# A change to a kernel

A Trainium2 kernel in raw Bass. Each change is traced through the code before it is run; then its result is given, and at the end why.

## The inputs

From the reference program:

~~~python
D_MODEL = 1024
BATCH = 1
SEQ = 1024
DEPTH = 2
CHUNK = 64
Q_BLOCK = 128
EPS = 1e-6
A_HEADS = D_MODEL // 128
A_HEAD_DIM = 64
A_V_DIM = 2 * A_HEAD_DIM
B_HEAD_DIM = 64
B_Q_HEADS = D_MODEL // B_HEAD_DIM
B_KV_HEADS = 4
B_GROUP = B_Q_HEADS // B_KV_HEADS
WINDOW = 128
WINDOW_CHUNKS = WINDOW // CHUNK
D_FF = 4 * D_MODEL
N_A = (DEPTH + 1) // 2
N_B = DEPTH - N_A
kernel_name = "yoco_diffattn_swa_sink_alibi_trunk"
_drawn_inputs = setup_inputs
def setup_inputs(seed: int = 0) -> dict:
    key = jax.random.key(seed)
    ks = jax.random.split(key, 24)
    f32 = jnp.float32
    res_scale = (2.0 * DEPTH) ** -0.5
    def nrm(k, shape, scale):
        return jax.random.normal(k, shape, f32) * scale
    def gain(k, shape):
        return 1.0 + 0.05 * jax.random.normal(k, shape, f32)
    a_qkv_out = 2 * A_HEADS * 2 * A_HEAD_DIM + A_HEADS * A_V_DIM
    return {
        "x": jax.random.normal(ks[0], (BATCH, SEQ, D_MODEL), f32),
        "attn_norm_g": gain(ks[1], (DEPTH, D_MODEL)),
        "mlp_norm_g": gain(ks[2], (DEPTH, D_MODEL)),
        "a_w_qkv": nrm(ks[3], (N_A, D_MODEL, a_qkv_out), D_MODEL ** -0.5),
        "a_q_norm_g": gain(ks[4], (N_A, A_HEAD_DIM)),
        "a_k_norm_g": gain(ks[5], (N_A, A_HEAD_DIM)),
        "a_lambda_q1": nrm(ks[6], (N_A, A_HEAD_DIM), 0.1),
        "a_lambda_k1": nrm(ks[7], (N_A, A_HEAD_DIM), 0.1),
        "a_lambda_q2": nrm(ks[8], (N_A, A_HEAD_DIM), 0.1),
        "a_lambda_k2": nrm(ks[9], (N_A, A_HEAD_DIM), 0.1),
        "a_subln_g": gain(ks[10], (N_A, A_V_DIM)),
        "a_w_o": nrm(ks[11], (N_A, A_HEADS * A_V_DIM, D_MODEL), (A_HEADS * A_V_DIM) ** -0.5 * res_scale),
        "kv_norm_g": gain(ks[12], (D_MODEL,)),
        "w_kv": nrm(ks[13], (D_MODEL, 2 * B_KV_HEADS * B_HEAD_DIM), D_MODEL ** -0.5),
        "kv_k_norm_g": gain(ks[14], (B_HEAD_DIM,)),
        "b_w_q": nrm(ks[15], (N_B, D_MODEL, B_Q_HEADS * B_HEAD_DIM), D_MODEL ** -0.5),
        "b_q_norm_g": gain(ks[16], (N_B, B_HEAD_DIM)),
        "b_sinks": nrm(ks[17], (N_B, B_Q_HEADS), 1.0),
        "b_w_o": nrm(ks[18], (N_B, B_Q_HEADS * B_HEAD_DIM, D_MODEL), (B_Q_HEADS * B_HEAD_DIM) ** -0.5 * res_scale),
        "mlp_w_up": nrm(ks[19], (DEPTH, D_MODEL, D_FF), D_MODEL ** -0.5),
        "mlp_w_down": nrm(ks[20], (DEPTH, D_FF, D_MODEL), D_FF ** -0.5 * res_scale),
    }
def setup_inputs(seed=0):
    import zlib
    import numpy as np
    out = dict(_drawn_inputs(seed))
    spreads = {}
    factors = {'a_q_norm_g': 3.183,
     'a_k_norm_g': 2.784,
     'a_lambda_q1': 5.37,
     'a_lambda_k2': 8.0,
     'kv_norm_g': 7.11,
     'kv_k_norm_g': 8.0,
     'b_q_norm_g': 8.0,
     'b_sinks': 8.0}
    for name, (base, spread) in spreads.items():
        noise = np.random.default_rng([zlib.crc32(name.encode()), seed]).standard_normal(out[name].shape)
        drawn = base * np.exp(spread * noise) if base else spread * noise
        out[name] = __import__('jax').numpy.asarray(drawn.astype(out[name].dtype))
    for name, factor in factors.items():
        out[name] = (out[name] * factor).astype(out[name].dtype)
    return out
~~~

## The kernel

This version passes the check below. Parts that the changes do not touch are left out, as marked.

~~~python
from contextlib import ExitStack
import concourse.bass as bass
import numpy as np
from concourse import mybir
ALU = mybir.AluOpType
ACT = mybir.ActivationFunctionType
F32 = mybir.dt.float32
F32R = mybir.dt.float32r
I32 = mybir.dt.int32
AX_X = mybir.AxisListType.X
P = 128
D = 1024
S = 1024
KC = D // P
NB = S // P
HALF = 512
NH = 8
HD = 64
KVH = 4
GRP = 4
CH = 64
FF = 4096
EPS = 1e-6
LAM0 = 0.2
QUARTERS = 4
SEG = KC + QUARTERS * 2 * KC
MASK = -1e30
LOWEST = -3.0e38
O_STEP = 3
CONSTS = 19
def lag_banks(s):
    return s // 4 + 1
def plan_a(first_use, attn, tail, qkv):
    uses = {}
    n = first_use
    for s in range(NB):
        if (s == 0 and tail) or (s > 0 and attn):
            for i in range(lag_banks((s - 1) % NB)):
                uses["lag", s, i] = n
                n += 1
        if s % 2 == 0 and (attn if s == 0 else qkv):
            uses["pair", s] = n
            n += 1
        if s == O_STEP and tail:
            for i in range(2):
                uses["o", i] = n
                n += 1
    return uses, n
def plan_b(first0, first1, steps, has_lag):
    uses = {}
# ... lines 51 to 62 left out
def trunk(nc, io):
    ctx = ExitStack()
    with ctx:
        def sb(name, shape, dt=F32, scope=ctx):
            return scope.enter_context(nc.sbuf_tensor(name, shape, dt))
        def sem(name):
            return ctx.enter_context(nc.semaphore(name))
        ident = sb("ident", [P, P])
# ... lines 71 to 81 left out
        slopes = sb("slopes", [P, NH + 16])
        k_gain = sb("k_gain", [P, NH])
        msq = sb("msq", [P, NB])
        row_r = sb("row_r", [P, NB])
        chain_v = sb("chain_v", [P, 8])
        chain_s = sb("chain_s", [P, NB * KVH], I32)
        chain_t = sb("chain_t", [P, 2, NB])
        chain_p = sb("chain_p", [P, 2, NB * KVH])
        chain_o = sb("chain_o", [P, NB])
        chain_q = sb("chain_q", [P, 8])
        stat_m = sb("stat_m", [P, 8])
        xT = sb("xT", [P, KC, S])
        oT = None
        base = ExitStack()
        scope_d = ExitStack()
        a_hi = sb("a_hi", [P, KC, S], F32R, scope_d)
        a_lo = sb("a_lo", [P, KC, S], F32R, scope_d)
        scope_d2 = ExitStack()
        b_hi = sb("b_hi", [P, KC, S], F32R, scope_d2)
# ... lines 101 to 133 left out
        scope_a = ExitStack()
# ... lines 135 to 139 left out
        kT_hi = [sb(f"kT_hi{i}", [P, S], F32R, scope_a) for i in range(2)]
        kT_lo = [sb(f"kT_lo{i}", [P, S], F32R, scope_a) for i in range(2)]
        qT_hi = sb("qT_hi", [P, S], F32R, scope_a)
        qT_lo = sb("qT_lo", [P, S], F32R, scope_a)
        dist_a = sb("dist_a", [P, S], F32, scope_a)
        p0 = [sb(f"p0_{i}", [P, S], F32, scope_a) for i in range(2)]
        p1 = sb("p1", [P, S], F32, scope_a)
        wT_hi = sb("wT_hi", [P, NB, P], F32R, scope_a)
        wT_lo = sb("wT_lo", [P, NB, P], F32R, scope_a)
        qk2 = sb("qk2", [P, 2, 2 * P], F32, scope_a)
        sq_a = sb("sq_a", [P, 2 * P], F32, scope_a)
        oraw = sb("oraw", [P, NB, P], F32, scope_a)
        ojunk = sb("ojunk", [P, 4, P], F32, scope_a)
        rstd_qk = sb("rstd_qk", [P, 8], F32, scope_a)
        rstd_o = sb("rstd_o", [P, NB], F32, scope_a)
        oss = sb("oss", [P, NB], F32, scope_a)
        ssum = [sb(f"ssum{i}", [P, 2, NB], F32, scope_a) for i in range(2)]
        s0sq = sb("s0sq", [P, NB], F32, scope_a)
        mx_a = sb("mx_a", [P, 2], F32, scope_a)
        nm_a = sb("nm_a", [P, 2], F32, scope_a)
        rcp_a = sb("rcp_a", [P, 1], F32, scope_a)
        coef_a = sb("coef_a", [P, 1], F32, scope_a)
        scope_a.close()
# ... lines 163 to 183 left out
        score = [ctx.enter_context(nc.psum_tensor(f"score{i}", [P, 2 * HALF], F32)) for i in range(2)]
        proj = ctx.enter_context(nc.psum_tensor("proj", [P, HALF], F32))
        trb = [ctx.enter_context(nc.psum_tensor(f"trb{i}", [P, HALF], F32)) for i in range(2)]
        pv = ctx.enter_context(nc.psum_tensor("pv", [P, HALF], F32))
        bank = [[score[i][:, HALF * h:HALF * (h + 1)] for h in range(2)] for i in range(2)]
        x_dram = nc.dram_tensor("xT_dram", [P, KC, S], F32, kind="Internal").ap()
# ... lines 190 to 197 left out
        qkv_ready, qkv_free, qkv_copied, sq_done, red_done = (
            sem("qkv_ready"), sem("qkv_free"), sem("qkv_copied"), sem("sq_done"), sem("red_done"))
        qk_rstd, qk_normed, pair_hi, kT_done = sem("qk_rstd"), sem("qk_normed"), sem("pair_hi"), sem("kT_done")
# ... lines 201 to 225 left out
        block = ctx.enter_context(nc.Block())
        def walk(eng, seg, run, before_down=None):
            first = seg * SEG
            def pairs(kind, half_start, quarter, lo, hi, **flags):
                def body(j):
                    for i in range(2):
                        run(kind, (half_start + j) * 2 + i, half_start + j, j * 2 + i, quarter, i, **flags)
                if hi - lo == 1:
                    body(lo)
                else:
                    with eng.Fori(lo, hi) as j:
                        body(j)
# ... lines 238 to 261 left out
        def chunk_of(t, c, half):
            cols = slice(HALF * half, HALF * (half + 1))
            if isinstance(c, int):
                return t[:, c, cols]
            return t[:, bass.ds(c, 1), cols].rearrange("p a n -> p (a n)")
        def one(t, c):
            return t[:, c:c + 1] if isinstance(c, int) else t[:, bass.ds(c, 1)]
        def run_heads(eng, head):
            head(-1, 1, False, False, True, True)
            head(0, 0, True, False, True, True)
            with eng.Fori(0, 2) as i:
                head(2 * i + 1, 1, True, True, True, True)
                head(2 * i + 2, 0, True, True, True, True)
            head(NH - 3, 1, True, True, True, True)
            head(NH - 2, 0, True, True, True, False)
            head(NH - 1, 1, True, True, False, False)
        def uses_a(h, attn, tail, qkv):
            if isinstance(h, int) and h == -1:
                k = 18
            elif isinstance(h, int) and h == 0:
                k = 3
            else:
                k = -1
            plan, _ = plan_a(k, attn, tail, qkv)
            return {key: (n % 2, h * 9 + n // 2, h * 18 + n) for key, n in plan.items()}
        def up_half(seg, quarter, chunk, half):
            return seg * 64 + quarter * 16 + chunk * 2 + half
        def out_index(chunk, half):
            return chunk * 2 + half
        def rsqrt_guess(dve, out, vec, n):
            v, sh = vec[:, 0:n], chain_s[:, 0:n]
            dve.drain()
            dve.tensor_scalar(sh, v.bitcast(I32), 1, None, ALU.logical_shift_right)
            dve.drain()
            return dve.tensor_scalar(out.bitcast(I32), sh, -1.0, float(0x5F3759DF), ALU.mult, ALU.add)
        def rsqrt_steps(eng, out, vec, t, n):
            v, t, half_v = vec[:, 0:n], t[:, 0, 0:n], t[:, 1, 0:n]
            eng.tensor_scalar(half_v, v, -0.5, None, ALU.mult)
            for i in range(3):
                if i:
                    eng.drain()
                eng.tensor_tensor(t, out, out, ALU.mult)
                eng.drain()
                eng.tensor_tensor(t, t, half_v, ALU.mult)
                eng.drain()
                eng.tensor_scalar(t, t, 1.5, None, ALU.add)
                eng.drain()
                last = eng.tensor_tensor(out, out, t, ALU.mult)
            return last
        def pair_of(s, par):
            if s == 0:
                return par, slice(6 * P, 8 * P)
            return 1 - par, slice((s - 2) * P, s * P)
        def score_cols(j, lo):
            first = HALF * (j % 2) + 256 * (j // 2)
            return score[0][:, first + lo:first + 256]
        def uses_b(g, lag, proj_on, which):
            if isinstance(g, int) and g == 0:
                plan, _ = plan_b(0, 0, list(which), False)
                return plan
            plan, _ = plan_b(-2, -2, list(which), True)
            return {k: (g * (8 if k[-1] == 0 else 9)) + n for k, n in plan.items()}
# ... lines 324 to 326 left out
        def _(sp):
            def col(dst, src):
                sp.dma_start(dst, src, allow_slow_non_contiguous=True).then_inc(const_in, 16)
# ... lines 330 to 345 left out
            wqkv = io["a_w_qkv"][0].rearrange("(k p) (t n) -> p k t n", p=P, t=3)
            def load_wa(hq, i):
                for t in range(3):
                    sp.dma_start(wa_raw[i][:, :, t, :],
                                 wqkv[:, 2 * i:2 * i + 2, t, bass.ds(hq * P, P)]).then_inc(wa_in[i], 16)
            for i in range(4):
                load_wa(0, i)
# ... lines 353 to 356 left out
            with sp.Fori(1, NH) as hq:
                for i in range(4):
                    sp.wait_ge(wa_lo_done, hq * 4 + (i - 3))
                    load_wa(hq, i)
            w_of = {
# ... lines 362 to 366 left out
                def load(kind, panel, chunk, quarter, slot):
                    w = w_of[kind][seg].rearrange("(k p) n -> p k n", p=P)
                    if kind == "up":
                        src = w[:, :, bass.ds((quarter * KC + chunk) * P, P)]
                    elif kind == "wo":
                        src = w[:, :, bass.ds(chunk * P, P)]
                    else:
                        src = w[:, bass.ds(quarter * KC, KC), bass.ds(chunk * P, P)]
                    if not isinstance(panel, int) or panel >= 2:
                        sp.wait_ge(w_lo_done, panel - 1)
                    sp.dma_start(w_raw[slot][:, :, :], src).then_inc(w_in[slot], 16)
# ... lines 378 to 411 left out
        def _(pool):
            pool.memset(ident[:, :], 0.0).then_inc(made, 1)
            pool.memset(ones[:, :], 1.0).then_inc(made, 1)
            for h in range(NH):
# ... lines 416 to 420 left out
                      allow_small_or_imprecise_dtypes=True).then_inc(made, 1)
            pool.wait_ge(made, 3)
            pool.affine_select(out=ident[:, :], in_=ident[:, :], compare_op=ALU.not_equal, fill=1.0, base=0,
                               pattern=[[-1, P]], channel_multiplier=1).then_inc(made2, 1)
            def norm_steps(out, vec, n):
                rsqrt_steps(pool, out, vec, chain_p, n)
                pool.drain()
            def head(h, par, attn, tail, qkv, more):
                for s in range(NB):
                    if s == 1 and tail:
                        pool.wait_ge(o_rstd, h)
                        norm_steps(rstd_o[:, :], chain_o, NB)
                        pool.tensor_tensor(oraw[:, :, :], oraw[:, :, :],
                                           rstd_o[:, :].unsqueeze(2).to_broadcast([P, NB, P]), ALU.mult)\
                            .then_inc(o_normed, 1)
                    if s % 2 == 1 and qkv:
                        pool.wait_ge(qk_rstd, h * 4 + 4 + s // 2 + 1)
                        norm_steps(rstd_qk[:, :], chain_q, 8)
                        v = qk2[:, :, :].rearrange("p a (b d) -> p (a b) d", d=HD)
                        pool.tensor_tensor(v, v, rstd_qk[:, :].unsqueeze(2).to_broadcast([P, 8, HD]), ALU.mult)\
                            .then_inc(qk_normed, 1)
            run_heads(pool, head)
            pool.wait_ge(o_rstd, NH)
            norm_steps(rstd_o[:, :], chain_o, NB)
            pool.tensor_tensor(oraw[:, :, :], oraw[:, :, :],
                               rstd_o[:, :].unsqueeze(2).to_broadcast([P, NB, P]), ALU.mult).then_inc(o_normed, 1)
            def add_square(z, half, clears):
                pool.wait_ge(x_sq, z + 1)
                pool.wait_ge(ss_added, z + (clears - 1))
                sh = ss[:, HALF * half:HALF * (half + 1)]
                pool.tensor_tensor(sh, sh, e1[half][:, :], ALU.add).then_inc(ss_added, 1)
# ... lines 452 to 478 left out
                def clear():
                    for half in range(2):
                        pool.memset(ss[:, HALF * half:HALF * (half + 1)], 0.0).then_inc(ss_added, 1)
# ... lines 482 to 498 left out
            def q_norm(t, par):
                pool.wait_ge(rstdb, t + 2)
                pool.wait_ge(pb_free, t + 2 * NB + 1)
                norm_steps(rstd_q[par][:, :], chain_b[par], GRP)
                v = qraw_b[par][:, :].rearrange("p (a d) -> p a d", d=HD)
                pool.tensor_tensor(v, v, rstd_q[par][:, :].unsqueeze(2).to_broadcast([P, GRP, HD]), ALU.mult)\
                    .then_inc(qb_normed, 1)
# ... lines 506 to 530 left out
        def _(act):
            def copy(out, in_, scale=1.0):
                return nc.scalar.activation(out, in_, ACT.Copy, scale=scale)
            act.wait_ge(const_in, 16 * CONSTS)
            for n in range(2 * KC):
                half, c = divmod(n, KC)
                act.wait_ge(x_tr, n + 1)
                ps = bank[n % 2][n // 2 % 2]
                copy(a_hi[:, c, HALF * half:HALF * (half + 1)], ps, gains[:, 0, c:c + 1]).then_inc(x_hi_done, 1)
                if n >= 2:
                    act.wait_ge(x_stored[n % 2], 16 * (n // 2))
                copy(x_stage[n % 2][:, :], ps).then_inc(x_staged, 1)
            act.wait_ge(small_mm, 1)
            nc.scalar.activation(lam_e[:, :], proj[:, 0:2], ACT.Exp).then_inc(lam_exp, 1)
            act.wait_ge(row_stats, 1)
            def wa_split(hq):
                if not isinstance(hq, int) or hq > 0:
                    act.wait_ge(qkv_ready, hq * NB)
                for i in range(4):
                    act.wait_ge(wa_in[i], hq * 48 + 48)
                    copy(wa_hi[:, 2 * i:2 * i + 2, :].rearrange("p k n -> p (k n)"),
                         wa_raw[i][:, :, :, :].rearrange("p k t n -> p (k t n)")).then_inc(wa_hi_done, 1)
            def head(h, par, attn, tail, qkv, more):
                uses = uses_a(h, attn, tail, qkv)
                hq = h + 1
                for s in range(NB):
                    t = h * NB + s
                    lag = ("lag", s, 0) in uses
                    for i in range(2):
                        if ("lag", s, i) in uses:
                            b, _, n = uses["lag", s, i]
                            blocks = (s - 1) % NB + 1
                            cols = P * (min(4 * i + 4, blocks) - 4 * i)
                            act.wait_ge(tr_ready, n + 1)
                            copy(wT_hi[:, 4 * i:4 * i + cols // P, :].rearrange("p a n -> p (a n)"),
                                 trb[b][:, 0:cols]).then_inc(wT_hi_done, 1)
                    if attn:
                        keys = P * (s + 1)
                        act.wait_ge(nm_ready, t + 1)
                        act.sem_inc(act_passed, 1)
                        for c, p in ((0, p0[s % 2]), (1, p1)):
                            nc.scalar.activation(p[:, 0:keys], p[:, 0:keys], ACT.Exp, bias=nm_a[:, c:c + 1],
                                                 scale=one(slopes, h),
                                                 accum_out=ssum[par][:, c, s:s + 1]).then_inc(exp_done, 1)
                    if ("pair", s) in uses:
                        b, _, n = uses["pair", s]
                        kp, cols = pair_of(s, par)
                        act.wait_ge(tr_ready, n + 1)
                        copy(qT_hi[:, cols], trb[b][:, 0:256])
                        copy(kT_hi[kp][:, cols], trb[b][:, 256:512], one(k_gain, hq if s else h)).then_inc(pair_hi, 1)
                    if qkv:
                        act.wait_ge(qkv_ready, t + NB + 1)
                        if s == 0 and tail:
                            act.wait_ge(pv_ready, h * NB)
                        copy(v_hi[1 - par][:, s, :], proj[:, 256:384], row_r[:, s:s + 1])
                        copy(qk2[:, s % 2, :], proj[:, 0:256]).then_inc(qkv_copied, 1)
                        if not isinstance(h, int) or h >= 0 or s:
                            act.wait_ge(red_done, t + NB)
                        act.wait_ge(qkv_copied, t + NB + 1)
                        nc.scalar.activation(sq_a[:, :], qk2[:, s % 2, :], ACT.Square).then_inc(sq_done, 1)
                        if s == NB - 1 and more:
                            wa_split(h + 2)
                    if s == O_STEP and tail:
                        evac_o(uses, h - 1)
                    if lag and (s - 1) % 4 == 3:
                        evac_pv(t - 1, (s - 1) % NB)
            def evac_o(uses, h):
                for i in range(2):
                    b, _, n = uses["o", i]
                    act.wait_ge(tr_ready, n + 1)
                    copy(chunk_of(oT, h, i), trb[b][:, :], gsub[:, 0:1]).then_inc(tr_free[b], 1)
            def evac_pv(t, s):
                act.wait_ge(pv_ready, t + 1)
                copy(oraw[:, s - 3:s + 1, :].rearrange("p a n -> p (a n)"), pv[:, :])
                for i in range(4):
                    last = nc.scalar.activation(ojunk[:, i, :], pv[:, P * i:P * (i + 1)], ACT.Square,
                                                accum_out=oss[:, s - 3 + i:s - 2 + i])
                last.then_inc(pv_free, 1)
            for half in range(2):
                act.wait_ge(x_stored[half], 16 * KC)
            wa_split(0)
            run_heads(act, head)
            for i in range(2):
                b, _, n = last_uses["lag", 0, i]
                act.wait_ge(tr_ready, n + 1)
                copy(wT_hi[:, 4 * i:4 * i + 4, :].rearrange("p a n -> p (a n)"), trb[b][:, :]).then_inc(wT_hi_done, 1)
            evac_pv(NH * NB - 1, NB - 1)
            evac_o(last_uses, NH - 1)
            def split_panel(panel, use, slot):
                act.wait_ge(w_in[slot], use * 16 + 16)
                if not isinstance(panel, int) or panel >= 2:
                    act.wait_ge(panel_half, panel * 2 - 2)
                copy(w_hi[slot][:, :, :].rearrange("p k n -> p (k n)"),
                     w_raw[slot][:, :, :].rearrange("p k n -> p (k n)")).then_inc(w_hi_done, 1)
            def next_input(z, clears, chunk, half, gain):
                copy(chunk_of(b_hi, chunk, half), chunk_of(xT, chunk, half),
                     1.0 if gain is None else one(gains[:, gain, :], chunk)).then_inc(b_hi_done, 1)
                act.wait_ge(ss_added, z + (clears - 1))
                act.sem_inc(act_passed, 1)
                nc.scalar.activation(e1[half][:, :], chunk_of(xT, chunk, half), ACT.Square).then_inc(x_sq, 1)
            def segment(seg):
                def run(kind, panel, use, chunk, quarter, slot, **flags):
# ... lines 633 to 661 left out
                def store_out(chunk):
                    for half in range(2):
                        n = out_index(chunk, half)
                        act.wait_ge(out_tr, n + 1)
                        if not isinstance(n, int) or n >= 2:
                            act.wait_ge(out_done[half], chunk * 16)
                        stage = ss[:, HALF * half:HALF * (half + 1)]
                        copy(stage, (proj, pv)[half][:, :]).then_inc(out_staged, 1)
                        act.wait_ge(out_staged, n + 1)
                        act.dma_start(
                            io["out"][0].rearrange("(h b p) d -> p h b d", h=2, p=P)[:, half, :, bass.ds(chunk * P, P)],
                            stage.rearrange("p (b d) -> p b d", d=P)).then_inc(out_done[half], 16)
                for c in range(KC):
# ... lines 675 to 677 left out
                    else:
                        act.wait_ge(ot_free, 32)
                    copy(a_hi[:, c, :], oT[:, c, :]).then_inc(o_split_hi, 1)
                    if c == 0:
                        split_panel(seg * SEG, seg * SEG // 2, 0)
# ... lines 683 to 687 left out
            def wb_split(job, gain):
                act.wait_ge(wb_in, job * 16 + 16)
                if not isinstance(job, int) or job > 0:
                    act.wait_ge(pb_ready, job * NB)
                for k in range(KC):
                    copy(wb_hi[:, k, :], wb_raw[:, k, :], gains[:, gain, k:k + 1]).then_inc(wb_hi_done, 1)
            def raw_and_squares(n, dst, red):
                act.wait_ge(pb_ready, n + 1)
                if not isinstance(red, int) or red > 0:
                    act.wait_ge(redb_done, red)
                nc.scalar.activation(sq_b[:, :], proj[:, 0:256], ACT.Square).then_inc(sqb_done, 1)
                copy(dst, proj[:, 0:256]).then_inc(pb_free, 1)
# ... lines 700 to 751 left out
        def _(dve):
            def low(out, full, hi, scale=None):
                if scale is None:
                    return nc.vector.tensor_tensor(out, full, hi.bitcast(F32), ALU.subtract)
                return nc.vector.scalar_tensor_tensor(out=out, in0=full, scalar=scale, in1=hi.bitcast(F32),
                                                      op0=ALU.mult, op1=ALU.subtract)
            def neg_abs(dist, masks):
                junk = x_junk[:, :] if dist is dist_a else sq_b[:, :]
                nc.vector.tensor_scalar(junk, dist[:, :], -1.0, None, ALU.mult)
                dve.drain()
                nc.vector.tensor_tensor(dist[:, :], dist[:, :], junk, ALU.min)
                for rows, cols in masks:
                    dve.drain()
                    last = nc.vector.memset(dist[rows, cols], MASK)
                return last
# ... lines 767 to 776 left out
            nc.vector.tensor_scalar(k_gain[:, :], k_gain[:, :], heads64[:, 4:5], None, ALU.mult)
            nc.vector.tensor_scalar(gsub[:, :], gsub[:, :], 1.0 - LAM0, None, ALU.mult).then_inc(sinks_done, 1)
            for n in range(2 * KC):
                half, c = divmod(n, KC)
# ... lines 781 to 793 left out
            def row_factors():
                dve.drain()
                nc.vector.tensor_scalar(chain_v[:, 0:NB], msq[:, :], 1.0 / D, EPS, ALU.mult, ALU.add)
                rsqrt_guess(dve, row_r[:, :], chain_v, NB)
                dve.drain()
                rsqrt_steps(dve, row_r[:, :], chain_v, chain_t, NB)
                return nc.vector.tensor_scalar(msq[:, :], chain_v[:, 0:NB], EPS, None, ALU.mult)
            row_factors()
            dve.drain()
            neg_abs(dist_a, [(slice(0, CH), slice(S - CH, S))]).then_inc(made3, 1)
            dve.wait_ge(lam_exp, 1)
            nc.vector.tensor_copy(sinks[:, :], proj[:, 16:32])
            nc.vector.tensor_tensor(neg_lam[:, :], lam_e[:, 1:2], lam_e[:, 0:1], ALU.subtract)
            dve.drain()
            nc.vector.tensor_scalar(neg_lam[:, :], neg_lam[:, :], -LAM0, None, ALU.add)
            dve.drain().then_inc(row_stats, 1)
            def wa_split(hq):
                for i in range(4):
                    dve.wait_ge(wa_hi_done, hq * 4 + i + 1)
                    low(wa_lo[:, 2 * i:2 * i + 2, :].rearrange("p k n -> p (k n)"),
                        wa_raw[i][:, :, :, :].rearrange("p k t n -> p (k t n)"),
                        wa_hi[:, 2 * i:2 * i + 2, :].rearrange("p k n -> p (k n)")).then_inc(wa_lo_done, 1)
            wa_split(0)
            def head(h, par, attn, tail, qkv, more):
                uses = uses_a(h, attn, tail, qkv)
                hq = h + 1
                for s in range(NB):
                    t = h * NB + s
                    keys = P * (s + 1)
                    if attn:
                        for c, p in ((0, p0[s % 2]), (1, p1)):
                            if c and not qkv:
                                dve.wait_ge(mixed, t)
                            dve.wait_ge(scores_ready, t * 2 + c + 1)
                            dve.sem_inc(dve_passed, 1)
                            nc.vector.tensor_tensor_reduce(
                                out=p[:, 0:keys], in0=score[c][:, 0:keys], in1=dist_a[:, S - keys:S],
                                scale=1.0, scalar=LOWEST, op0=ALU.add, op1=ALU.max,
                                accum_out=mx_a[:, c:c + 1]).then_inc(score_max, 1)
                        dve.wait_ge(score_max, t * 2 + 2)
                        nc.vector.tensor_scalar(nm_a[:, :], mx_a[:, :], one(slopes, h), -1.0, ALU.mult, ALU.mult)\
                            .then_inc(nm_ready, 1)
                    for i in range(2):
                        if ("lag", s, i) in uses:
                            low_wT(uses["lag", s, i], i, (s - 1) % NB, wt_use(h, s, i))
                    if s == 1 and tail:
                        o_factors(h, 1 - par)
                    if ("pair", s) in uses:
                        b, _, n = uses["pair", s]
                        kp, cols = pair_of(s, par)
                        dve.wait_ge(pair_hi, (h * 4 + 4 + s // 2) if s else hq * 4)
                        low(kT_lo[kp][:, cols], trb[b][:, 256:512], kT_hi[kp][:, cols], one(k_gain, hq if s else h))\
                            .then_inc(kT_done, 1)
                        low(qT_lo[:, cols], trb[b][:, 0:256], qT_hi[:, cols]).then_inc(tr_free[b], 1)
                    if attn:
                        dve.wait_ge(exp_done, t * 2 + 2)
                        nc.vector.reciprocal(rcp_a[:, :], ssum[par][:, 1, s:s + 1])
                        dve.drain()
                        nc.vector.scalar_tensor_tensor(out=coef_a[:, :], in0=ssum[par][:, 0, s:s + 1],
                                                       scalar=neg_lam[:, 0:1], in1=rcp_a[:, :],
                                                       op0=ALU.mult, op1=ALU.mult)
                        dve.drain()
                        p = p0[s % 2][:, 0:keys]
                        nc.vector.scalar_tensor_tensor(out=p, in0=p1[:, 0:keys], scalar=coef_a[:, 0:1], in1=p,
                                                       op0=ALU.mult, op1=ALU.add).then_inc(mixed, 1)
                    if qkv:
                        dve.wait_ge(qkv_copied, t + NB + 1)
                        low(v_lo[1 - par][:, s, :], proj[:, 256:384], v_hi[1 - par][:, s, :], row_r[:, s:s + 1])\
                            .then_inc(qkv_free, 1)
                        dve.wait_ge(sq_done, t + NB + 1)
                        m = stat_m[:, 4 * (s % 2):4 * (s % 2) + 4]
                        nc.vector.tensor_reduce(m, sq_a[:, :].rearrange("p (a d) -> p a d", d=HD), AX_X, ALU.add)\
                            .then_inc(red_done, 1)
                        if s % 2 and (not isinstance(h, int) or h >= 0 or s > 1):
                            dve.wait_ge(qk_normed, hq * 4 + s // 2)
                        dve.wait_ge(red_done, t + NB + 1)
                        nc.vector.tensor_scalar(chain_q[:, 4 * (s % 2):4 * (s % 2) + 4], m, 1.0 / HD, msq[:, s:s + 1],
                                                ALU.mult, ALU.add)
                        if s % 2:
                            rsqrt_guess(dve, rstd_qk[:, :], chain_q, 8).then_inc(qk_rstd, 1)
                        if s == NB - 1 and more:
                            wa_split(h + 2)
            def low_wT(use, i, block_s, wt):
                b, _, n = use
                cols = P * (min(4 * i + 4, block_s + 1) - 4 * i)
                view = lambda w: w[:, 4 * i:4 * i + cols // P, :].rearrange("p a n -> p (a n)")
                dve.wait_ge(wT_hi_done, wt + 1)
                low(view(wT_lo), trb[b][:, 0:cols], view(wT_hi)).then_inc(tr_free[b], 1)
            def o_factors(done, par):
                dve.wait_ge(pv_free, done * 2)
                s0 = ssum[par][:, 0, :]
                nc.vector.tensor_tensor(s0sq[:, :], s0, s0, ALU.mult)
                nc.vector.tensor_scalar(chain_o[:, :], oss[:, :], 1.0 / P, None, ALU.mult)
                dve.drain()
                nc.vector.scalar_tensor_tensor(out=chain_o[:, :], in0=s0sq[:, :], scalar=EPS,
                                               in1=chain_o[:, :], op0=ALU.mult, op1=ALU.add)
                rsqrt_guess(dve, rstd_o[:, :], chain_o, NB).then_inc(o_rstd, 1)
            def wt_use(h, s, i):
                block_s = (s - 1) % NB
                before = sum(lag_banks(x) for x in range(block_s))
                return (h - 1 if s == 0 else h) * 12 + before + i
# ... lines 895 to 898 left out
            def split_panel(panel, use, slot):
                dve.wait_ge(w_hi_done, panel + 1)
                low(w_lo[slot][:, :, :].rearrange("p k n -> p (k n)"),
                    w_raw[slot][:, :, :].rearrange("p k n -> p (k n)"),
                    w_hi[slot][:, :, :].rearrange("p k n -> p (k n)")).then_inc(w_lo_done, 1)
            def segment(seg):
                def run(kind, panel, use, chunk, quarter, slot, **flags):
# ... lines 906 to 927 left out
                    for half in range(2):
                        if kind == "wo":
                            dve.wait_ge(b_hi_done, chunk * 2 + (32 * seg + half + 1))
                            low(chunk_of(b_lo, chunk, half), chunk_of(xT, chunk, half), chunk_of(b_hi, chunk, half),
                                one(gains[:, 1 + seg, :], chunk)).then_inc(b_split, 1)
                        if kind == "down" and flags.get("last") and seg == 0:
                            dve.wait_ge(b_hi_done, chunk * 2 + (16 + half + 1))
                            low(chunk_of(b_lo, chunk, half), chunk_of(xT, chunk, half), chunk_of(b_hi, chunk, half))\
                                .then_inc(b_split, 1)
                def mlp_factor():
                    for half in range(2):
                        dve.wait_ge(ss_sum, 3 * seg + half + 1)
                        cols = slice(HALF * half, HALF * (half + 1))
                        nc.vector.tensor_scalar(r2[:, cols], (proj, pv)[half][:, :], 1.0 / D, EPS, ALU.mult, ALU.add)
                        dve.drain()
                        nc.vector.reciprocal(r2[:, cols], r2[:, cols])
                    dve.drain().then_inc(r2_ready, 1)
                for c in range(KC):
                    dve.wait_ge(o_split_hi, seg * KC + c + 1)
# ... lines 947 to 960 left out
            def wb_split(job, gain):
                for k in range(KC):
                    dve.wait_ge(wb_hi_done, job * KC + k + 1)
                    low(wb_lo[:, k, :], wb_raw[:, k, :], wb_hi[:, k, :], gains[:, gain, k:k + 1])\
                        .then_inc(wb_lo_done, 1)
            def norms(t, s):
                n = t + NB
                vec, out = chain_b[s % 2], rstd_q[s % 2][:, :]
                dve.wait_ge(sqb_done, n + 1)
                nc.vector.tensor_reduce(stat_m[:, 0:4], sq_b[:, :].rearrange("p (a d) -> p a d", d=HD), AX_X,
                                        ALU.add).then_inc(redb_done, 1)
                if not isinstance(t, int) or t >= 2:
                    dve.wait_ge(qb_normed, t - 1)
                dve.wait_ge(redb_done, n + 1)
                nc.vector.tensor_scalar(vec[:, :], stat_m[:, 0:4], 1.0 / HD, msq[:, s:s + 1], ALU.mult, ALU.add)
                rsqrt_guess(dve, out, vec, 4).then_inc(rstdb, 1)
# ... lines 977 to 1050 left out
        def _(pe):
            def mm(out, a, b, start, stop, **kw):
                return nc.tensor.matmul(out, a, b, start=start, stop=stop, **kw)
            def three(out, a, b, start, stop):
                mm(out, a[0], b[0], start, False)
                mm(out, a[0], b[1], False, False)
                return mm(out, a[1], b[0], False, stop)
# ... lines 1058 to 1069 left out
            mm(proj[:, 0:2], ones[0:HD, :], lam_pr[:, :], True, True)
            mm(proj[:, 16:32], ones[0:16, :], sink_dg[:, :], True, True).then_inc(small_mm, 1)
            pe.wait_ge(row_stats, 1)
            def bank_for(b, before):
                if not isinstance(before, int) or before > 0:
                    pe.wait_ge(tr_free[b], before)
            def transpose_weights(uses, s, block_s, tw):
                pe.wait_ge(mixed, tw + 1)
                for i in range(lag_banks(block_s)):
                    b, before, n = uses["lag", s, i]
                    bank_for(b, before)
                    for kc in range(4 * i, min(4 * i + 4, block_s + 1)):
                        last = nc.tensor.transpose(trb[b][:, P * (kc - 4 * i):P * (kc - 4 * i + 1)],
                                                   p0[block_s % 2][:, P * kc:P * (kc + 1)], ident[:, :])
                    last.then_inc(tr_ready, 1)
            def values(uses, s, block_s, done, vp):
                for i in range(lag_banks(block_s)):
                    b, before, _ = uses["lag", s, i]
                    pe.wait_ge(tr_free[b], before + 1)
                if block_s % 4 == 0 and (not isinstance(done, int) or done > 0):
                    pe.wait_ge(pv_free, done)
                at = P * (block_s % 4)
                for kc in range(block_s + 1):
                    last = three(pv[:, at:at + P], (wT_hi[:, kc, :], wT_lo[:, kc, :]),
                                 (v_hi[vp][:, kc, :], v_lo[vp][:, kc, :]), kc == 0, kc == block_s)
                last.then_inc(pv_ready, 1)
            def transpose_outputs(uses, done):
                pe.wait_ge(o_normed, done)
                for i in range(2):
                    b, before, _ = uses["o", i]
                    bank_for(b, before)
                    for s in range(4):
                        last = nc.tensor.transpose(trb[b][:, P * s:P * (s + 1)], oraw[:, 4 * i + s, :], ident[:, :])
                    last.then_inc(tr_ready, 1)
            def head(h, par, attn, tail, qkv, more):
                uses = uses_a(h, attn, tail, qkv)
                for s in range(NB):
                    t = h * NB + s
                    if attn:
                        if s % 2 == 0:
                            pe.wait_ge(kT_done, h * 4 + s // 2 + 1)
                        for c in range(2):
                            rows = slice(HD * c, HD * (c + 1))
                            if not isinstance(h, int) or h or s:
                                pe.wait_ge(score_max, t * 2 + c - 1)
                            for k0 in range(0, P * (s + 1), HALF):
                                k1 = min(k0 + HALF, P * (s + 1))
                                q = slice(P * s, P * (s + 1))
                                last = three(score[c][:, k0:k1], (qT_hi[rows, q], qT_lo[rows, q]),
                                             (kT_hi[par][rows, k0:k1], kT_lo[par][rows, k0:k1]), True, True)
                            last.then_inc(scores_ready, 1)
                    lag = ("lag", s, 0) in uses
                    if lag:
                        transpose_weights(uses, s, (s - 1) % NB, t - 1)
                    if ("pair", s) in uses:
                        b, before, _ = uses["pair", s]
                        pe.wait_ge(qk_normed, (h * 4 + 4 + s // 2) if s else h * 4 + 4)
                        bank_for(b, before)
                        for i in range(4):
                            last = nc.tensor.transpose(trb[b][:, P * i:P * (i + 1)],
                                                       qk2[:, i % 2, P * (i // 2):P * (i // 2 + 1)], ident[:, :])
                        last.then_inc(tr_ready, 1)
                    if qkv:
                        if not isinstance(h, int) or h >= 0 or s:
                            pe.wait_ge(qkv_free, t + NB)
                        for k in range(KC):
                            if s == 0 and k % 2 == 0:
                                pe.wait_ge(wa_lo_done, h * 4 + 4 + k // 2 + 1)
                            tok = slice(P * s, P * (s + 1))
                            last = three(proj[:, 0:384], (a_hi[:, k, tok], a_lo[:, k, tok]),
                                         (wa_hi[:, k, :], wa_lo[:, k, :]), k == 0, k == KC - 1)
                        last.then_inc(qkv_ready, 1)
                    if s == O_STEP and tail:
                        transpose_outputs(uses, h)
                    if lag:
                        values(uses, s, (s - 1) % NB, h * 2 + (s - 1) // 4, par if s else 1 - par)
# ... lines 1146 to 1182 left out
                def transpose_out(chunk):
                    for half in range(2):
                        n = out_index(chunk, half)
                        pe.wait_ge(x_added, 64 + 48 + n + 1)
                        if not isinstance(n, int) or n >= 2:
                            pe.wait_ge(out_staged, n - 1)
                        for b in range(4):
                            last = nc.tensor.transpose((proj, pv)[half][:, P * b:P * (b + 1)],
                                                       e1[half][:, P * b:P * (b + 1)], ident[:, :])
                        last.then_inc(out_tr, 1)
                def sum_squares():
                    pe.wait_ge(ss_added, 18 + 36 * seg)
                    for half in range(2):
                        mm((proj, pv)[half][:, :], ones[:, :], ss[:, HALF * half:HALF * (half + 1)], True, True)\
                            .then_inc(ss_sum, 1)
# ... lines 1198 to 1307 left out
_INS = ["x", "attn_norm_g", "mlp_norm_g", "a_w_qkv", "a_q_norm_g", "a_k_norm_g", "a_lambda_q1", "a_lambda_k1",
        "a_lambda_q2", "a_lambda_k2", "a_subln_g", "a_w_o", "kv_norm_g", "w_kv", "kv_k_norm_g", "b_w_q",
        "b_q_norm_g", "b_sinks", "b_w_o", "mlp_w_up", "mlp_w_down"]
def kernel(**inputs):
# ... lines 1312 to 1317 left out
    for name in _INS:
        a = _np.ascontiguousarray(inputs[name])
        arrays[f"in_{name}"] = a
        io[name] = nc.dram_tensor(f"in_{name}", a.shape, _mybir.dt.from_np(a.dtype), kind="ExternalInput").ap()
    io["out"] = nc.dram_tensor("out", (1, S, D), F32, kind="ExternalOutput").ap()
# ... lines 1323 to 1326 left out
~~~

## The check

Each version is built for the chip and then run in the instruction-level simulator with its race detector on. The run must end, and the outputs must be finite and agree with the reference within bounds. A version can fail by a data race, a semaphore race, a deadlock, NaN or inf, wrong values, a read of memory that it has not written, or a refusal by the build. The simulator fills memory that was never written with NaN and refuses most reads of bytes that still belong to an earlier tile.

## Change 1, to the kernel above

~~~diff
--- before.py
+++ after.py
@@ -38,7 +38,7 @@
             for i in range(lag_banks((s - 1) % NB)):
                 uses["lag", s, i] = n
                 n += 1
-        if s % 2 == 0 and (attn if s == 0 else qkv):
+        if s % 2 == 1 and (attn if s == 1 else qkv):
             uses["pair", s] = n
             n += 1
         if s == O_STEP and tail:
@@ -146,10 +146,9 @@
         p1 = sb("p1", [P, S], F32, scope_a)
         wT_hi = sb("wT_hi", [P, NB, P], F32R, scope_a)
         wT_lo = sb("wT_lo", [P, NB, P], F32R, scope_a)
-        qk2 = sb("qk2", [P, 2, 2 * P], F32, scope_a)
+        qk2 = sb("qk2", [P, 4, 2 * P], F32, scope_a)
         sq_a = sb("sq_a", [P, 2 * P], F32, scope_a)
         oraw = sb("oraw", [P, NB, P], F32, scope_a)
-        ojunk = sb("ojunk", [P, 4, P], F32, scope_a)
         rstd_qk = sb("rstd_qk", [P, 8], F32, scope_a)
         rstd_o = sb("rstd_o", [P, NB], F32, scope_a)
         oss = sb("oss", [P, NB], F32, scope_a)
@@ -296,11 +295,12 @@
             return dve.tensor_scalar(out.bitcast(I32), sh, -1.0, float(0x5F3759DF), ALU.mult, ALU.add)
         def rsqrt_steps(eng, out, vec, t, n):
             v, t, half_v = vec[:, 0:n], t[:, 0, 0:n], t[:, 1, 0:n]
-            eng.tensor_scalar(half_v, v, -0.5, None, ALU.mult)
             for i in range(3):
                 if i:
                     eng.drain()
                 eng.tensor_tensor(t, out, out, ALU.mult)
+                if i == 0:
+                    eng.tensor_scalar(half_v, v, -0.5, None, ALU.mult)
                 eng.drain()
                 eng.tensor_tensor(t, t, half_v, ALU.mult)
                 eng.drain()
@@ -309,9 +309,9 @@
                 last = eng.tensor_tensor(out, out, t, ALU.mult)
             return last
         def pair_of(s, par):
-            if s == 0:
+            if s == 1:
                 return par, slice(6 * P, 8 * P)
-            return 1 - par, slice((s - 2) * P, s * P)
+            return 1 - par, slice((s - 3) * P, (s - 1) * P)
         def score_cols(j, lo):
             first = HALF * (j % 2) + 256 * (j // 2)
             return score[0][:, first + lo:first + 256]
@@ -427,18 +427,18 @@
                 pool.drain()
             def head(h, par, attn, tail, qkv, more):
                 for s in range(NB):
+                    if s % 2 == 1 and qkv:
+                        pool.wait_ge(qk_rstd, h * 4 + 4 + s // 2 + 1)
+                        norm_steps(rstd_qk[:, :], chain_q, 8)
+                        v = qk2[:, s % 4 - 1:s % 4 + 1, :].rearrange("p a (b d) -> p (a b) d", d=HD)
+                        pool.tensor_tensor(v, v, rstd_qk[:, :].unsqueeze(2).to_broadcast([P, 8, HD]), ALU.mult)\
+                            .then_inc(qk_normed, 1)
                     if s == 1 and tail:
                         pool.wait_ge(o_rstd, h)
                         norm_steps(rstd_o[:, :], chain_o, NB)
                         pool.tensor_tensor(oraw[:, :, :], oraw[:, :, :],
                                            rstd_o[:, :].unsqueeze(2).to_broadcast([P, NB, P]), ALU.mult)\
                             .then_inc(o_normed, 1)
-                    if s % 2 == 1 and qkv:
-                        pool.wait_ge(qk_rstd, h * 4 + 4 + s // 2 + 1)
-                        norm_steps(rstd_qk[:, :], chain_q, 8)
-                        v = qk2[:, :, :].rearrange("p a (b d) -> p (a b) d", d=HD)
-                        pool.tensor_tensor(v, v, rstd_qk[:, :].unsqueeze(2).to_broadcast([P, 8, HD]), ALU.mult)\
-                            .then_inc(qk_normed, 1)
             run_heads(pool, head)
             pool.wait_ge(o_rstd, NH)
             norm_steps(rstd_o[:, :], chain_o, NB)
@@ -577,17 +577,17 @@
                         kp, cols = pair_of(s, par)
                         act.wait_ge(tr_ready, n + 1)
                         copy(qT_hi[:, cols], trb[b][:, 0:256])
-                        copy(kT_hi[kp][:, cols], trb[b][:, 256:512], one(k_gain, hq if s else h)).then_inc(pair_hi, 1)
+                        copy(kT_hi[kp][:, cols], trb[b][:, 256:512], one(k_gain, h if s == 1 else hq)).then_inc(pair_hi, 1)
                     if qkv:
                         act.wait_ge(qkv_ready, t + NB + 1)
                         if s == 0 and tail:
                             act.wait_ge(pv_ready, h * NB)
                         copy(v_hi[1 - par][:, s, :], proj[:, 256:384], row_r[:, s:s + 1])
-                        copy(qk2[:, s % 2, :], proj[:, 0:256]).then_inc(qkv_copied, 1)
+                        copy(qk2[:, s % 4, :], proj[:, 0:256]).then_inc(qkv_copied, 1)
                         if not isinstance(h, int) or h >= 0 or s:
                             act.wait_ge(red_done, t + NB)
                         act.wait_ge(qkv_copied, t + NB + 1)
-                        nc.scalar.activation(sq_a[:, :], qk2[:, s % 2, :], ACT.Square).then_inc(sq_done, 1)
+                        nc.scalar.activation(sq_a[:, :], qk2[:, s % 4, :], ACT.Square).then_inc(sq_done, 1)
                         if s == NB - 1 and more:
                             wa_split(h + 2)
                     if s == O_STEP and tail:
@@ -602,8 +602,9 @@
             def evac_pv(t, s):
                 act.wait_ge(pv_ready, t + 1)
                 copy(oraw[:, s - 3:s + 1, :].rearrange("p a n -> p (a n)"), pv[:, :])
+                act.drain()
                 for i in range(4):
-                    last = nc.scalar.activation(ojunk[:, i, :], pv[:, P * i:P * (i + 1)], ACT.Square,
+                    last = nc.scalar.activation(pv[:, P * i:P * (i + 1)], pv[:, P * i:P * (i + 1)], ACT.Square,
                                                 accum_out=oss[:, s - 3 + i:s - 2 + i])
                 last.then_inc(pv_free, 1)
             for half in range(2):
@@ -841,8 +842,8 @@
                     if ("pair", s) in uses:
                         b, _, n = uses["pair", s]
                         kp, cols = pair_of(s, par)
-                        dve.wait_ge(pair_hi, (h * 4 + 4 + s // 2) if s else hq * 4)
-                        low(kT_lo[kp][:, cols], trb[b][:, 256:512], kT_hi[kp][:, cols], one(k_gain, hq if s else h))\
+                        dve.wait_ge(pair_hi, h * 4 + 4 + s // 2)
+                        low(kT_lo[kp][:, cols], trb[b][:, 256:512], kT_hi[kp][:, cols], one(k_gain, h if s == 1 else hq))\
                             .then_inc(kT_done, 1)
                         low(qT_lo[:, cols], trb[b][:, 0:256], qT_hi[:, cols]).then_inc(tr_free[b], 1)
                     if attn:
@@ -1123,11 +1124,12 @@
                         transpose_weights(uses, s, (s - 1) % NB, t - 1)
                     if ("pair", s) in uses:
                         b, before, _ = uses["pair", s]
-                        pe.wait_ge(qk_normed, (h * 4 + 4 + s // 2) if s else h * 4 + 4)
+                        pe.wait_ge(qk_normed, h * 4 + 4 + s // 2)
                         bank_for(b, before)
                         for i in range(4):
                             last = nc.tensor.transpose(trb[b][:, P * i:P * (i + 1)],
-                                                       qk2[:, i % 2, P * (i // 2):P * (i // 2 + 1)], ident[:, :])
+                                                       qk2[:, (s - 3) % 4 + i % 2, P * (i // 2):P * (i // 2 + 1)],
+                                                       ident[:, :])
                         last.then_inc(tr_ready, 1)
                     if qkv:
                         if not isinstance(h, int) or h >= 0 or s:
~~~

### Trace

1. Hunks in order.
 - `plan_a`: pair uses of `trb` move from even to odd `s`.
 - Buffers: `qk2` grows to 4 slots, `ojunk` goes (4 KiB total before and after: 2 KiB added, 2 KiB removed).
 - `rsqrt_steps`: the `half_v` write moves behind the first `t` product.
 - `pair_of`: s=1 takes columns 6P:8P; others take (s-3)P:(s-1)P.
 - Pool `head`: the qk norm now precedes the o norm, on slots `s % 4 - 1:s % 4 + 1`.
 - ACT: gain index, slots `s % 4`; `evac_pv` drains and squares `pv` in place.
 - DVE: the `pair_hi` threshold and gain index.
 - PE: the `qk_normed` threshold and slot `(s - 3) % 4 + i % 2`.

2. Bank numbering. Does the count of uses per head change? Head -1 has pairs at 3, 5, 7: n = 18, 19, 20, so global uses 0, 1, 2. Head 0 starts at 3 with 10 lags and 4 pairs, reaching 16. Head 1 starts at 18-1 = 17. Full heads use 12+4+2 = 18. Head 7 has one pair, at s=1, as it had one at s=0. The numbering holds. Within a step PE issues lag, pair, o, which is the plan's order. At s=3 there are now four uses: lag in x, pair in y, o0 in x, o1 in y. `bank_for` makes o0 follow the lag's `tr_free` and o1 the pair's; both are released by DVE before its mix, and neither needs the o transposes. No cycle there.

3. Slots of `qk2`. Blocks 0..7 go to slots 0,1,2,3,0,1,2,3. The s=3 pair reads (0)%4 = 0,1 (blocks 0,1). The s=5 pair reads 2,3, s=7 reads 0,1 (blocks 4,5), and the next head's s=1 reads (-2)%4 = 2,3 (blocks 6,7). Columns from `pair_of` agree: 0:2P, 2P:4P, 4P:6P, 6P:8P. Overwrites: slot 0 at s=4 follows ACT's own `act.wait_ge(tr_ready, n + 1)` at s=3; slot 2 at s=2 follows the one at s=1. These are ordered.

4. Thresholds. Pool's increment at (h, s odd) brings `qk_normed` to h*4+4+s//2+1. PE at s=3 waits h*4+5, which is blocks 0,1; at s=1 it waits h*4+4, the preceding head's last. Head 7 waits 32 = 8 heads times 4. `pair_hi`: head -1 gives 1, 2, 3, head 0 at s=1 gives 4, and DVE waits h*4+4+s//2 = 1, 2, 3, 4. `kT_done` for head h: h*4+1..3 come from the previous head, h*4+4 from its s=1, and PE first asks h*4+4 at s=6, the first score touching column 6P. The counts match.

5. `qT_hi` has one copy. At s=3 ACT rewrites columns 0:2P after `tr_ready`; PE's score matmuls for s=0..3 come earlier and the Trainium skill's TensorE page states that MATMULs complete in program order. At s=7, columns 4P:6P are past use. At s=1, columns 6P:8P were last read by the previous head's s=7. Nothing live is replaced.

6. `rsqrt_steps`. `t` and `half_v` are separate halves of the scratch; the drain after both precedes `t * half_v`. Earlier readers of both are behind the last drains. The arithmetic is unchanged. One side effect: on Pool the only read of `chain_q` now comes one instruction later.

7. `evac_pv`. `act.drain()` separates the copy's read from the in-place squares; each square writes fp32 to the bytes it reads, and ScalarE may write 4-byte PSUM data. PE next writes `pv` only after `pe.wait_ge(pv_free, done)` for the first block of a group, and blocks of the evacuated group are complete by `pv_ready`. Legal and ordered.

8. Pool order at s=1. The qk norm waits for DVE's `qk_rstd` at the end of step 1. DVE, PE and ACT need `o_normed` only from PE's s=3, so step 1 finishes without it. No deadlock. `oraw` is rewritten by ACT at s=4, after `evac_o` at s=3.

9. What did the removed even-step pair order? On DVE at even s the old `dve.wait_ge(pair_hi, h*4+4+s//2)` came before the qkv part. It reached back through ACT's `pair_hi`, PE's `tr_ready`, and `pe.wait_ge(qk_normed, ...)` to Pool's norm of the preceding odd step. Now look at `chain_q`. Pool at s=1 reads all eight columns: `norm_steps(rstd_qk[:, :], chain_q, 8)`, through `eng.tensor_scalar(half_v, v, -0.5, ...)`. DVE at s=2 writes `chain_q[:, 4 * (s % 2):4 * (s % 2) + 4]` = columns 0:4. Its explicit guard is `if s % 2 and (...): dve.wait_ge(qk_normed, hq * 4 + s // 2)`, so none applies at s=2.

10. Does another chain reach Pool? Take h=-1, s=2, no attention. DVE waits `qkv_copied` 3, `sq_done` 3, `red_done` 3. ACT's copy waits `qkv_ready` 3 and its square waits `red_done` 2. PE's projection waits `qkv_free` 2. None of these needs `qk_normed` 1; PE first waits for that at s=3. In head 0, s=2 adds `scores_ready`, `exp_done`, `mixed`, `kT_done` 2 (signalled at h=-1, s=5) and lag `tr_free`; these carry at most earlier norms, not the s=1 one. The same gap exists at s=4, s=6 and at the next head's s=0, where the pair wait has moved to s=1.

11. Is `rstd_qk` hit too? DVE's guess is written at odd s only, after the explicit `qk_normed` wait. `chain_q[:, 4:8]` is likewise covered. Only columns 0:4 at even steps are exposed.

12. Weighing. Slots, counts, banks, gains and the in-place square hold. The fault is the Pool read of `chain_q` at step 1 against the DVE write of columns 0:4 at step 2, first met in head -1. Pool will usually read long before the write, so values would probably come out right, but no semaphore orders the pair, and the race detector is expected to report it as a data race. A small chance of passing remains if detection depends on actual overlap.

Verdict before the run: it fails with a data race (chance of passing: 7 in 100).

### Result

The version failed with a data race.

~~~text
RaceCondition: Single-core race (core 0)
WRITE(chain_q) without proper synchronization with prior op READ(chain_q) which is Pool instruction #43, but this WRITE is only synchronized with Pool instructions through #41.
Prior Instruction I-533 :  PL TensorScalarPtr out=[dt.float32@chain_p_set+32:[[64, 128], [1, 8]]] in=[dt.float32@chain_q_set:[[8, 128], [1, 8]], -0.5] op0=AluOpType.mult reverse0=False op1=AluOpType.bypass reverse1=False apply_transpose=False is_tensor_scalar_addr=False is_scalar_tensor_tensor=False is_tensor_tensor_scan=False negate_second_output=False 
Current Instruction I-6058 : DVE TensorScalarPtr wait:S[red_done]>=3 out=[dt.float32@chain_q_set:[[8, 128], [1, 4]]] in=[dt.float32@stat_m_set:[[8, 128], [1, 4]], 0.015625, dt.float32@msq_set+2:[[8, 128], [1, 1]]] op0=AluOpType.mult reverse0=False op1=AluOpType.add reverse1=False apply_transpose=False is_tensor_scalar_addr=False is_scalar_tensor_tensor=False is_tensor_tensor_scan=False negate_second_output=False 
Prior Instruction Traceback:
  File
~~~

## Trying a fix

Steps 9 and 10 found it: Pool #43, I-533, reads chain_q for half_v; DVE I-6058, after red_done>=3, writes columns 0:4 at head -1, s=2, synchronized only through Pool #41. The traceback is cut. The qk_normed guard must cover even steps, whose threshold is also hq * 4 + s // 2.

~~~diff
--- before.py
+++ after.py
@@ -866,5 +866,5 @@
                         nc.vector.tensor_reduce(m, sq_a[:, :].rearrange("p (a d) -> p a d", d=HD), AX_X, ALU.add)\
                             .then_inc(red_done, 1)
-                        if s % 2 and (not isinstance(h, int) or h >= 0 or s > 1):
+                        if not isinstance(h, int) or h >= 0 or s > 1:
                             dve.wait_ge(qk_normed, hq * 4 + s // 2)
                         dve.wait_ge(red_done, t + NB + 1)
~~~

At s=2, 4 and 6 DVE now waits for the norm of the step before, and at s=0 for the preceding head's last. Pool needs only the qk_rstd that DVE has already given, and at s=1 it runs the qk norm before the o norm, so no cycle appears. The next qk_normed increment follows each wait. Counts and space stay unchanged. The main risk is a second race behind the first, in the moved pair uses or the in-place squares. Chance of passing: 87 in 100.

The patched version passed the check.

The run confirms that the wait at even steps orders the write and that the build, the counts and the values hold; the version was not run on a chip. It cures the fault and gives up only the overlap of Pool's norm with DVE's `chain_q` write at the following even step and with what DVE does after it; DVE's work earlier in that step may still overlap the norm. "Pool needs only the qk_rstd" is false at s=4 with `tail`: `pool.wait_ge(o_rstd, h)` comes first, and DVE has given that too. An increment of a separate semaphore on Pool's `half_v` read, awaited before the even-step write, would also order the two (not run).

## Why change 1 failed

In the kernel before the change the guard skipped even steps too. There the even-step pair protected the write: DVE's `pair_hi` wait led through ACT and `tr_ready` to PE's `qk_normed` wait.

The rule comes from the Trainium skill's architecture overview: engines run independently, and unsynchronised access to the same memory is a real hazard. A late Pool on a chip could read the next block's statistics (not run).

The trace in hindsight. Steps 9 and 10 decided it: the removed even-step `pair_hi` chain, then the walk through head -1 at s=2. The recounts hold: uses 3 to 16 in head 0, `qk_normed` 32 for head 7, and `kT_done` 2 signalled at s=5 of head -1. The first result settles the doubt in step 12 whether the detector would need an actual overlap: the missing ordering was enough. The remark there that values "would probably come out right" is a guess and was not run. The gaps that step 10 names at s=4, s=6 and the next s=0 are the same fault; the patched version closes them with the same wait, because `hq * 4 + s // 2` counts the norm of the preceding odd step at each of them.

To carry over. When a change moves a step of a software pipeline to other iterations, list every buffer whose reuse was ordered only through that step's waits, and check that each write to it is still ordered after the earlier reads, by its own wait or by another chain. A guard that covers only some iterations, as `s % 2` did here, shows where to look first.
